# A change to a kernel

A Trainium2 kernel in raw Bass. Each change is traced through the code before it is run; then its result is given, and at the end why.

## The inputs

From the reference program:

~~~python
D_MODEL = 2048
BATCH = 1
SEQ = 256
DEPTH = 2
N_MIXERS = 2
SSD_EXPAND = 2
D_INNER = SSD_EXPAND * D_MODEL
HEAD_DIM = 64
N_HEADS = D_INNER // HEAD_DIM
N_GROUPS = 8
HEADS_PER_GROUP = N_HEADS // N_GROUPS
D_STATE = 128
CONV_WIDTH = 5
CHUNK = 128
D_BC = N_GROUPS * D_STATE
D_XBC = D_INNER + 2 * D_BC
D_IN_PROJ = D_INNER + D_XBC + 2 * N_HEADS
DT_MIN = 1e-3
DT_MAX = 1e-1
A_INIT_MIN = 1.0
A_INIT_MAX = 16.0
POOL_WINDOWS = (2, 4, 8, 16)
N_POOL_GROUPS = len(POOL_WINDOWS)
POOL_GROUP_DIM = D_MODEL // N_POOL_GROUPS
D_FF = 4 * D_MODEL
DEEPNORM_ALPHA = (2.0 * DEPTH) ** 0.25
DEEPNORM_BETA = (8.0 * DEPTH) ** -0.25
LN_EPS = 1e-5
RMS_EPS = 1e-5
N_SSD_LAYERS = (DEPTH + 1) // 2
N_POOL_LAYERS = DEPTH // 2
kernel_name = "bidir_ssd_pool_hybrid_deepnorm"
_drawn_inputs = setup_inputs
def setup_inputs(seed: int = 0) -> dict:
    key = jax.random.key(seed)
    ks = jax.random.split(key, 20)
    f32 = jnp.float32
    nrm = lambda k, shape: jax.random.normal(k, shape, f32)
    x = nrm(ks[0], (BATCH, SEQ, D_MODEL))
    ssd_in_proj = nrm(ks[1], (N_SSD_LAYERS, D_MODEL, D_IN_PROJ)) * D_MODEL ** -0.5
    ssd_conv_w = nrm(ks[2], (N_SSD_LAYERS, CONV_WIDTH, 1, D_XBC)) * CONV_WIDTH ** -0.5
    ssd_conv_b = 0.01 * nrm(ks[3], (N_SSD_LAYERS, D_XBC))
    u_dt = jax.random.uniform(ks[4], (N_SSD_LAYERS, 2, N_HEADS), f32)
    dt0 = jnp.exp(u_dt * (math.log(DT_MAX) - math.log(DT_MIN)) + math.log(DT_MIN))
    dt0 = jnp.maximum(dt0, 1e-4)
    ssd_dt_bias = dt0 + jnp.log(-jnp.expm1(-dt0))
    ssd_A_log = jnp.log(jax.random.uniform(ks[5], (N_SSD_LAYERS, 2, N_HEADS), f32, A_INIT_MIN, A_INIT_MAX))
    ssd_D = 1.0 + 0.1 * nrm(ks[6], (N_SSD_LAYERS, N_HEADS))
    ssd_norm_w = 1.0 + 0.1 * nrm(ks[7], (N_SSD_LAYERS, D_INNER))
    ssd_out_proj = nrm(ks[8], (N_SSD_LAYERS, D_INNER, D_MODEL)) * (D_INNER ** -0.5 * DEEPNORM_BETA)
    pool_w = nrm(ks[9], (N_POOL_LAYERS, N_POOL_GROUPS, POOL_GROUP_DIM, POOL_GROUP_DIM)) * (POOL_GROUP_DIM ** -0.5 * DEEPNORM_BETA)
    pool_b = 0.01 * nrm(ks[10], (N_POOL_LAYERS, N_POOL_GROUPS, POOL_GROUP_DIM))
    pool_scale = 1.0 + 0.1 * nrm(ks[11], (N_POOL_LAYERS, D_MODEL))
    mlp_w1 = nrm(ks[12], (DEPTH, D_MODEL, D_FF)) * D_MODEL ** -0.5
    mlp_w2 = nrm(ks[13], (DEPTH, D_FF, D_MODEL)) * (D_FF ** -0.5 * DEEPNORM_BETA)
    ln_mix_g = 1.0 + 0.1 * nrm(ks[14], (DEPTH, D_MODEL))
    ln_mix_b = 0.01 * nrm(ks[15], (DEPTH, D_MODEL))
    ln_ffn_g = 1.0 + 0.1 * nrm(ks[16], (DEPTH, D_MODEL))
    ln_ffn_b = 0.01 * nrm(ks[17], (DEPTH, D_MODEL))
    return {"x": x, "ssd_in_proj": ssd_in_proj, "ssd_conv_w": ssd_conv_w, "ssd_conv_b": ssd_conv_b,
            "ssd_dt_bias": ssd_dt_bias, "ssd_A_log": ssd_A_log, "ssd_D": ssd_D, "ssd_norm_w": ssd_norm_w,
            "ssd_out_proj": ssd_out_proj, "pool_w": pool_w, "pool_b": pool_b, "pool_scale": pool_scale,
            "mlp_w1": mlp_w1, "mlp_w2": mlp_w2, "ln_mix_g": ln_mix_g, "ln_mix_b": ln_mix_b,
            "ln_ffn_g": ln_ffn_g, "ln_ffn_b": ln_ffn_b}
def setup_inputs(seed=0):
    import zlib
    import numpy as np
    out = dict(_drawn_inputs(seed))
    spreads = {}
    factors = {'ssd_conv_b': 8.0, 'ssd_D': 2.688, 'pool_b': 8.0, 'ln_mix_b': 3.93, 'ln_ffn_b': 4.138}
    for name, (base, spread) in spreads.items():
        noise = np.random.default_rng([zlib.crc32(name.encode()), seed]).standard_normal(out[name].shape)
        drawn = base * np.exp(spread * noise) if base else spread * noise
        out[name] = __import__('jax').numpy.asarray(drawn.astype(out[name].dtype))
    for name, factor in factors.items():
        out[name] = (out[name] * factor).astype(out[name].dtype)
    return out
~~~

## The kernel

This version passes the check below. Parts that the changes do not touch are left out, as marked.

~~~python
from contextlib import ExitStack
import concourse.bass as bass
from concourse import mybir
F32 = mybir.dt.float32
F32R = mybir.dt.float32r
ALU = mybir.AluOpType
ACT = mybir.ActivationFunctionType
P = 128
DM = 2048
T = 256
TT = T // P
DEPTH = 2
DI = 2 * DM
HD = 64
NH = DI // HD
NG = 8
HPG = NH // NG
# ... lines 18 to 20 left out
NB = 512
KT = DM // P
CT = NB // P
XS0, B0, DT0 = DI, 2 * DI, 2 * DI + 2 * NG * P
CH_B = DI // P
CK = 8
CHUNKS = DFF // (CK * P)
WINDOWS = (2, 4, 8, 16)
ALPHA = (2.0 * DEPTH) ** 0.25
# ... lines 30 to 34 left out
SUBK = 2
class Pos:
    def __init__(self, base, step=0, loop=None):
        self.base, self.step, self.loop = base, step, loop
    def __add__(self, k):
        return Pos(self.base + k, self.step, self.loop)
    def times(self, k):
        return Pos(self.base * k, self.step * k, self.loop)
    def half(self):
        assert self.step % 2 == 0
        return Pos(self.base // 2, self.step // 2, self.loop)
    def slot(self, n):
        assert self.step % n == 0
        return self.base % n
    @property
    def n(self):
        return self.base if self.loop is None else self.loop * self.step + self.base
# ... lines 52 to 55 left out
def wait(eng, sem, pos):
    if pos.loop is None and pos.base <= 0:
        return
    eng.wait_ge(sem, pos.n)
# ... lines 60 to 65 left out
Q_D3, S_D3 = Q_SSD + 3 * 8, S_SSD + 3 * 48
Q_M0, S_M0 = Q_D3 + 8, S_D3 + 16
Q_POOL, S_POOL = Q_M0 + 4 + 2 * (CHUNKS - 1), S_M0 + 32 * CHUNKS
# ... lines 69 to 75 stand in the diff
        def sb(name, shape, dt=F32):
            return ctx.enter_context(nc.sbuf_tensor(name, shape, dt))
        def pb(name, shape):
            return ctx.enter_context(nc.psum_tensor(name, shape, F32))
        def sem(name):
            return ctx.enter_context(nc.semaphore(name))
        x = sb("x", [P, TT, DM])
        xt_raw = x[:].rearrange("p t n -> p (t n)").rearrange("p (k n) -> p k n", k=KT)
        xT_both = sb("xT", [P, KT, 2, T], F32R)
        xT = [xT_both[:, :, i, :] for i in range(2)]
        hT = [sb("hTh", [P, CK, T], F32R), sb("hTl", [P, CK, T], F32R)]
        raw = sb("raw", [P, RAW, SUBK, NB])
        whi = sb("whi", [P, RING, SUBK, NB], F32R)
# ... lines 89 to 94 stand in the diff
        gb = area_a[:].rearrange("p (m n) -> p m n", m=2)
        area_b = sb("area_b", [P, 4 * TT * NB])
        quarter = [area_b[:, i * TT * NB:(i + 1) * TT * NB] for i in range(4)]
# ... lines 98 to 103 left out
        psc = area_b[:].rearrange("p (m n) -> p m n", m=2)
# ... lines 105 to 108 left out
        ptmp = area_c[:, 2 * NB:3 * NB]
# ... lines 110 to 116 left out
        bands = area_d[:, 0:4 * TT * T].rearrange("p (w s t) -> p w s t", w=4, s=TT)
# ... lines 118 to 124 left out
        dskip = sb("dskip", [P, NH])
        dtp = sb("dtp", [P, 4])
        ss = sb("ss", [P, TT, 3])
        bst = sb("bst", [P, TT, 4, 6])
        mv = sb("mv", [P, TT, 5])
        acc = [[pb(f"acc{i}{t}", [P, NB]) for t in range(TT)] for i in range(2)]
# ... lines 131 to 136 stand in the diff
        hi_ready, lo_ready, w_used = sem("hi_ready"), sem("lo_ready"), sem("w_used")
        acc_full = [sem(f"acc_full{i}") for i in range(2)]
        acc_free = [[sem(f"acc_free{i}{t}") for t in range(TT)] for i in range(2)]
        xt_in = [sem(f"xt_in_part{c}") for c in range(4)]
        xt_hi, xt_lo, x_in = sem("xt_hi"), sem("xt_lo"), sem("x_in")
        ident_in, const_in, eps_set = sem("ident_in"), sem("const_in"), sem("eps_set")
        scores_set = sem("scores_set")
        tr_done, tr_hi, tr_lo = sem("tr_done"), sem("tr_hi"), sem("tr_lo")
        up_full, up_low, up_free, up_sq, up_hi, up_lo = (
            sem(n) for n in ("up_full", "up_low", "up_free", "up_sq", "up_hi", "up_lo"))
        alt_full = [sem(f"alt_full{i}") for i in range(2)]
        alt_free = [[sem(f"alt_free{i}{t}") for t in range(TT)] for i in range(2)]
        x_scaled, squared = sem("x_scaled"), sem("squared")
        h_tr = [sem(f"h_tr{t}") for t in range(TT)]
        h_hi = [sem(f"h_hi{t}") for t in range(TT)]
        h_lo = [sem(f"h_lo{t}") for t in range(TT)]
        ln_vec = [sem(f"ln_vec{t}") for t in range(TT)]
        ln_root = [sem(f"ln_root{t}") for t in range(TT)]
        ln_act = [sem(f"ln_act{t}") for t in range(TT)]
        x_norm = [sem(f"x_norm{t}") for t in range(TT)]
        q3_gain, x_norm_q3 = sem("q3_gain"), sem("x_norm_q3")
        gb_in = sem("gb_in")
        stored = sem("stored")
        dt_vec, dt_act = sem("dt_vec"), sem("dt_act")
        f_ready, f_saved, col_tr, col_done = (sem(n) for n in ("f_ready", "f_saved", "col_tr", "col_done"))
        cv_tr, cvin_full, pad_set, tap_done, cv_silu = (
            sem(n) for n in ("cv_tr", "cvin_full", "pad_set", "tap_done", "cv_silu"))
        cur_half = sem("cur_half")
        back_tr, xs_out, cur_done, sc_done, sc_out = (
            sem(n) for n in ("back_tr", "xs_out", "cur_done", "sc_done", "sc_out"))
        mask_in = [sem(f"mask_unit{u}_in") for u in range(4)]
        f_in = [sem(f"f_unit{u}_in") for u in range(4)]
        e_exp, m_part, m_done, yd_done = (sem(n) for n in ("e_exp", "m_part", "m_done", "yd_done"))
        xw_done, gy_skip, off_done, off_scaled = (
            sem(n) for n in ("xw_done", "gy_skip", "off_done", "off_scaled"))
        gy_yd, gy_off, gated, sumsq, rooted, inv_root, gy_done = (
            sem(n) for n in ("gy_yd", "gy_off", "gated", "sumsq", "rooted", "inv_root", "gy_done"))
        gy_tr, gy_hi, gy_lo, z_silu = sem("gy_tr"), sem("gy_hi"), sem("gy_lo"), sem("z_silu")
        bands_in, psc_in, bias_scaled, pool_added, pool_bias = (
            sem(n) for n in ("bands_in", "psc_in", "bias_scaled", "pool_added", "pool_bias"))
        pool_alpha = sem("pool_alpha")
# ... lines 178 to 183 left out
        def alt_bank(i, n):
            return Bank(alt[i], alt_free[i], alt_full[i], n, n + 1, n + 1)
# ... lines 186 to 204 left out
        def _(sp):
# ... lines 206 to 231 left out
            sp.wait_ge(xt_lo, 4)
            for t in range(TT):
                sp.dma_start(x[:, t, :], x_rows[:, t, :]).then_inc(x_in, 16)
# ... lines 235 to 251 left out
                for i in range(2):
                    load(Pos(S_POOL + 2 * g + i), pool_w[g][:, SUBK * i:SUBK * (i + 1), :])
            load_mlp(S_M1, 1)
# ... lines 255 to 261 stand in the diff
                    sp.dma_start(out_rows[:, t, cs], x[:, t, cs]).then_inc(stored, 16)
            sp.wait_ge(stored, 16 * TT * 4)
        @block.tensor
        def _(pe):
            def rows(t):
                return slice(t * P, (t + 1) * P)
            def products(lhs, kts, t, q, s, first, last):
# ... lines 269 to 272 left out
                for i, kt in enumerate(kts):
# ... lines 274 to 276 left out
                    hi, lo = whi[:, slot, i % SUBK, :], wlo[:, slot, i % SUBK, :]
# ... lines 278 to 280 left out
                    mm = pe.matmul(dst, lhs[0][:, kt, rows(t)], lo, start=False, stop=end)
                    if t == 1 and i % SUBK == SUBK - 1:
                        mm.then_inc(w_used, 1)
                    elif end:
                        mm.then_inc(bk.full, 1)
# ... lines 286 to 298 left out
            def down(q, s, after=none, kts=range(CK), n=0):
                for t in range(TT):
                    products(hT, kts, t, q, s, True, True)
                    after(2 * n + t)
            def turn_x(first, t, ready, quarters=range(4)):
                for i in quarters:
# ... lines 305 to 307 left out
                    for k in range(CT):
                        mm = pe.transpose(tb[u % 2][:, k * P:(k + 1) * P],
# ... lines 310 to 367 left out
            def score(g):
                pe.wait_ge(cur_done, (g + 1).n)
                wait(pe, gy_lo, g.times(4))
                for t in range(TT):
                    mm = pe.matmul(sbk[1][:, t * T:(t + 1) * T], cur[:, 0, rows(t)], cur[:, 1, :], start=True, stop=True)
                mm.then_inc(sc_done, 1)
            def turn_back(g):
                pe.wait_ge(cv_silu, (g + (4 + 1)).n)
                pe.wait_ge(cvin_full, (g.times(2) + 2 * (4 + 1)).n)
                for t in range(TT):
                    for j in range(CT):
                        mm = pe.transpose(tb[t][:, j * P:(j + 1) * P], cv[:, j, rows(t)], ident[:])
                mm.then_inc(back_tr, 1)
            def diag(g, u):
# ... lines 382 to 386 left out
                for h in range(4):
                    cs = slice((4 * hh + h) * HD, (4 * hh + h + 1) * HD)
                    mm = pe.matmul(sbk[0][:, cs], unit[u][:, 0, h, :], xs[:, t, cs], start=True, stop=True)
# ... lines 390 to 397 left out
            def turn_gy(g):
                pe.wait_ge(gy_done, (g.times(2) + 2).n)
                pe.wait_ge(gy_off, (g.times(2) + 2).n)
                for b in range(2):
                    for k in range(2):
                        for t in range(TT):
                            ch = 2 * b + k
                            mm = pe.transpose(sbk[b][:, (2 * k + t) * P:(2 * k + t + 1) * P],
# ... lines 406 to 431 left out
            def turn_cols(k):
                if k == 2:
# ... lines 434 to 437 left out
                    for t in range(TT):
                        mm = pe.transpose(tb[0][:, (2 + t) * P:(3 + t) * P], dtw[:, 4, rows(t)], ident[:])
                    mm.then_inc(col_tr, 1)
# ... lines 441 to 447 left out
            with pe.Fori(0, 3) as c:
# ... lines 449 to 454 left out
                for n in range(4):
                    down(q + (2 + n), s + (16 + 4 * n), lambda k: chain(ge, 4 + k), n=n)
# ... lines 457 to 463 stand in the diff
                if LAST_SSD.get(k, 7) < 7:
                    chain(g7, LAST_SSD[k])
                if k == 5:
                    turn_gy(g7)
            for n in range(4):
                down(Pos(Q_D3 + n), Pos(S_D3 + 2 * n), last_ssd, range(0, 4), n)
# ... lines 470 to 472 left out
            def up(u, s):
                for i in range(KT // SUBK):
# ... lines 475 to 481 left out
                    for m in range(CT):
                        for j in range(SUBK):
                            kt = SUBK * i + j
                            end = kt == KT - 1
                            mm = pe.matmul(up_banks[u.slot(2)][m][:, 0:T], wlo[:, slot, j, m * P:(m + 1) * P],
# ... lines 487 to 491 left out
            def first_chunk(q, s, u, n, first_group):
                wide_renewed(q, s, *first_group)
                wide(q + 1, s + 8, lambda k: turn_h(u, k) if k < TT else None)
                for t in range(TT):
                    pe.wait_ge(h_lo[t], (u + 1).n)
                    products(hT, range(0, 4), t, q + 2, s + 16, True, False)
                    turn_h(u + 1, t)
                for t in range(TT):
                    pe.wait_ge(h_lo[t], (u + 2).n)
                    products(hT, range(4, 8), t, q + 2, s + 18, False, True)
                down(q + 3, s + 20)
                for i in range(2):
                    down(alt_bank(i, n), s + (24 + 4 * i))
            def mlp_chunk(q, s, u, n, last=False):
# ... lines 506 to 522 left out
                else:
                    for i in range(2):
                        down(alt_bank(i, n), s + (24 + 4 * i))
            def mlp(q0, s0, layer, i, first):
                u0, v0, n0, last = 2 * layer, 2 * (CHUNKS - 1) * layer, CHUNKS * layer, CHUNKS - 1
                first_chunk(Pos(q0), Pos(s0), Pos(u0), Pos(n0), (first, x_ready(i)))
                with pe.Fori(0, CHUNKS - 2) as c:
                    mlp_chunk(Pos(q0 + 4, 2, c), Pos(s0 + 32, 32, c), Pos(v0, 2, c), Pos(n0 + 1, 1, c))
# ... lines 531 to 553 stand in the diff
            for i in range(2):
                for t in range(TT):
                    pe.wait_ge(alt_free[i][t], CHUNKS)
# ... lines 557 to 559 left out
            for g, (q, s, kts) in enumerate(pool_groups):
                if g < 3:
                    pool_x(g + 1)
                pe.wait_ge(tr_lo, 8 + 2 * g + 2)
# ... lines 564 to 571 left out
        def _(act):
            def split_hi(s):
# ... lines 574 to 576 left out
                act.copy(whi[:, s.slot(RING)], raw[:, r]).then_inc(hi_ready, 1)
# ... lines 578 to 591 left out
            def out_of_psum(q, t, s_end, dst, func, width=NB):
                full(q, t, s_end)
                act.activation(dst, acc[q.slot(2)][t][:, 0:width], func).then_inc(acc_free[q.slot(2)][t], 1)
            def hi_x(first, t, quarters=range(4)):
# ... lines 596 to 603 stand in the diff
                act.wait_ge(cv_tr, (k + 1).n)
                for t in range(TT):
                    act.copy(cvin[:, :, PAD + t * P:PAD + (t + 1) * P],
                             tb[t][:].rearrange("p (j n) -> p j n", j=CT)).then_inc(cvin_full, 1)
# ... lines 608 to 610 left out
            def decay(g, u):
                t, hh = u // 2, u % 2
                act.wait_ge(f_in[u], (g + 1).times(32).n)
                for d in range(2):
                    for h in range(4):
                        ex = act.activation(unit[u][:, d, h, :], unit[u][:, d, h, :], ACT.Exp,
                                            bias=cols[:, t, bass.ds(g.times(HPG).n + d * NH + 4 * hh + h, 1)])
# ... lines 618 to 630 left out
            def chain(g, k, zq=None, z_end=None):
# ... lines 632 to 666 left out
                elif k == 7:
# ... lines 668 to 672 left out
                    for t in range(TT):
                        act.wait_ge(sumsq, (g.times(2) + (t + 1)).n)
                        act.activation(ss[:, t, 1:2], ss[:, t, 0:1], ACT.Sqrt, bias=eps[:],
                                       scale=1.0 / NB).then_inc(rooted, 1)
# ... lines 677 to 692 left out
            def z_group(q, s, g, before):
# ... lines 694 to 696 left out
                for i in range(4):
                    split_hi(s + (8 + i))
                for k in range(1, 4):
# ... lines 700 to 706 stand in the diff
                    act.wait_ge(dt_vec, 4)
                    act.activation(dtw[:, 3, :], dtw[:, 1, :], ACT.Ln).then_inc(dt_act, 1)
                    act.wait_ge(dt_vec, 9)
# ... lines 710 to 712 left out
                    act.activation(dtw[0:h, 4, 0:P], f[0:h, 0:P], ACT.Exp, scale=-1.0,
                                   bias=f[0:h, P - 1:P]).then_inc(dt_act, 1)
                    act.activation(dtw[h:P, 4, 0:P], f[h:P, P:T], ACT.Exp, scale=-1.0,
                                   bias=f[h:P, P:P + 1]).then_inc(dt_act, 1)
                    act.activation(dtw[0:h, 4, P:T], f[0:h, P:T], ACT.Exp).then_inc(dt_act, 1)
                    act.activation(dtw[h:P, 4, P:T], f[h:P, 0:P], ACT.Exp).then_inc(dt_act, 1)
                elif k == 2:
                    act.wait_ge(col_tr, 1)
                    act.copy(cols[:], tb[0][:].rearrange("p (k n) -> p k n", k=4)).then_inc(col_done, 1)
            def scale_x(t):
                act.wait_ge(x_in, 16 * TT)
                act.activation(x[:, t, :], x[:, t, :], ACT.Copy, scale=ALPHA).then_inc(x_scaled, 1)
            for c in range(4):
                act.wait_ge(xt_in[c], 16)
                act.copy(xT[0][:, CT * c:CT * (c + 1), :], xt_raw[:, CT * c:CT * (c + 1), :]).then_inc(xt_hi, 1)
# ... lines 728 to 782 left out
            def norm(i, t):
# ... lines 784 to 786 left out
                for j in range(4):
                    cs = slice(j * NB, (j + 1) * NB)
                    act.activation(x[:, t, cs], x[:, t, cs], ACT.Identity, bias=mv[:, t, 4:5],
                                   scale=mv[:, t, 3:4]).then_inc(ln_act[t], 1)
            def quick_norm(i):
                act.wait_ge(ln_vec[1], LN_BASE[1][i] + 5)
                act.activation(mv[:, 1, 2:3], mv[:, 1, 1:2], ACT.Sqrt, bias=eps[:]).then_inc(ln_root[1], 1)
                act.wait_ge(ln_vec[1], LN_BASE[1][i] + 8)
                act.activation(x[:, 1, 3 * NB:], x[:, 1, 3 * NB:], ACT.Identity, bias=mv[:, 1, 4:5],
                               scale=mv[:, 1, 3:4]).then_inc(ln_act[1], 4)
# ... lines 797 to 814 left out
            def hi_h(u, t):
                act.wait_ge(h_tr[t], (u + 1).n)
                kt = CT * u.slot(2)
                act.copy(hT[0][:, kt:kt + CT, t * P:(t + 1) * P],
                         tb[t][:].rearrange("p (k n) -> p k n", k=CT)).then_inc(h_hi[t], 1)
            def first_chunk(q, s, u):
                hidden(q, s + 8, u, 0)
                for i in range(4):
                    split_hi(s + (8 + i))
                hidden(q, s + 8, u, 1)
                def second(k):
                    if k < 2:
                        hi_h(u, k)
                    else:
                        hidden(q + 1, s + 16, u + 1, k - 2)
                blocks(s + 8, 2, 4, second)
                for t in range(TT):
                    for i in range(2):
                        split_hi(s + (20 + 2 * t + i))
                    hi_h(u + 1, t)
                blocks(s + 20, 3, 4)
# ... lines 836 to 842 left out
            def hi_up(u):
                for h in range(2):
                    kt = CT * u.slot(2) + 2 * h
                    act.wait_ge(up_sq, (u.times(2) + (h + 1)).n)
                    act.copy(hT[0][:, kt:kt + 2, :], hr_up[:, 2 * h:2 * h + 2, :]).then_inc(up_hi, 1)
# ... lines 848 to 862 left out
            def mlp(q0, s0, layer):
                v0, last = 2 * (CHUNKS - 1) * layer, CHUNKS - 1
                first_chunk(Pos(q0), Pos(s0), Pos(2 * layer))
                with act.Fori(0, CHUNKS - 2) as c:
                    mlp_chunk(Pos(s0 + 32, 32, c), Pos(v0, 2, c))
                mlp_chunk(Pos(s0 + 32 * last), Pos(v0 + 2 * (last - 1)), last=True)
            act.wait_ge(yd_done, 4 * NG)
            renew_x(0, Pos(S_M0), 0)
            mlp(Q_M0, S_M0, 0)
# ... lines 872 to 883 stand in the diff
            hi_pool(1)
            hi_pool(2)
# ... lines 886 to 893 left out
        def _(dve):
            def split_lo(s):
                r, slot = s.slot(RAW), s.slot(RING)
                dve.wait_ge(hi_ready, (s + 1).n)
                dve.tensor_tensor(wlo[:, slot], raw[:, r], whi[:, slot].bitcast(F32), ALU.subtract).then_inc(lo_ready, 1)
# ... lines 899 to 912 left out
            def lo_of(dst, src, hi, done):
                dve.tensor_tensor(dst, src, hi.bitcast(F32), ALU.subtract).then_inc(done, 1)
# ... lines 915 to 922 stand in the diff
                cs, free = slice(n * NB, (n + 1) * NB), bk.free[t]
                if first:
                    dve.scalar_tensor_tensor(x[:, t, cs], x[:, t, cs], ALPHA, bk.tiles[t][:],
                                             ALU.mult, ALU.add).then_inc(free, 1)
                else:
                    dve.tensor_tensor(x[:, t, cs], x[:, t, cs], bk.tiles[t][:], ALU.add).then_inc(free, 1)
# ... lines 929 to 931 left out
            def stats(t, n):
                dve.bn_stats(bst[:, t, n, :], x[:, t, n * NB:(n + 1) * NB]).then_inc(ln_vec[t], 1)
            def down(q, s, n, after=none, subs=4, first=False, norm=False, done=0):
                def both(t):
                    add_x(q, s + subs, t, n, first, norm)
                    after(2 * n + t)
                blocks(s, 1, subs, both, done)
            def set_pads():
                dve.memset(cvin[:, :, 0:PAD], 0.0).then_inc(pad_set, 1)
                dve.memset(cvin[:, :, PAD + T:PAD + T + PAD], 0.0).then_inc(pad_set, 1)
# ... lines 942 to 955 left out
            def gy_low(g):
                for k in range(CT):
                    dve.wait_ge(gy_hi, (g.times(CT) + 2 * (k // 2 + 1)).n)
                    kt = CT * g.slot(2) + k
# ... lines 960 to 1032 left out
            def dt_steps(k):
# ... lines 1034 to 1056 left out
                for t in range(TT):
                    for fwd in (True, False):
                        part = slice(0, h) if fwd else slice(h, P)
                        ts = slice(t * P, (t + 1) * P)
# ... lines 1061 to 1070 left out
            def mean_var(i, t):
                dve.wait_ge(ln_vec[t], LN_BASE[t][i] + 4)
                dve.bn_aggr(mv[:, t, 0:2], bst[:, t].rearrange("p j n -> p (j n)")).then_inc(ln_vec[t], 1)
            def factors(i, t):
# ... lines 1075 to 1077 left out
                dve.scalar_tensor_tensor(mv[:, t, 4:5], mv[:, t, 0:1], -1.0, mv[:, t, 3:4],
                                         ALU.mult, ALU.mult).then_inc(ln_vec[t], 1)
            def gains(i, t, quarters=range(3)):
                dve.wait_ge(gb_in, 32 * (i + 1))
                for j in quarters:
                    cs = slice(j * NB, (j + 1) * NB)
                    dve.wait_ge(ln_act[t], 4 * i + j + 1)
                    dve.tensor_tensor(x[:, t, cs], x[:, t, cs], gb[:, 0, cs], ALU.mult).then_inc(ln_vec[t], 1)
            def quick_norm(i):
                def centre(j):
                    cs = slice(j * NB, (j + 1) * NB)
                    dve.scalar_tensor_tensor(x[:, 1, cs], x[:, 1, cs], mv[:, 1, 0:1], gb[:, 0, cs],
                                             ALU.subtract, ALU.mult).then_inc(ln_vec[1], 1)
                mean_var(i, 1)
                dve.wait_ge(gb_in, 32 * (i + 1))
                dve.wait_ge(ln_vec[1], LN_BASE[1][i] + 5)
                centre(0)
                dve.wait_ge(ln_root[1], i + 1)
                dve.reciprocal(mv[:, 1, 3:4], mv[:, 1, 2:3]).then_inc(ln_vec[1], 1)
                dve.wait_ge(ln_vec[1], LN_BASE[1][i] + 7)
                dve.scalar_tensor_tensor(mv[:, 1, 4:5], mv[:, 1, 0:1], -1.0, mv[:, 1, 3:4],
                                         ALU.mult, ALU.mult).then_inc(ln_vec[1], 1)
                for j in range(3):
                    cs = slice(j * NB, (j + 1) * NB)
                    if j > 0:
                        centre(j)
# ... lines 1104 to 1109 stand in the diff
                early = len(adds) > 2
                if early:
# ... lines 1112 to 1133 left out
                split_lo(s + 7)
                gains(i, 1, (2, 3))
                for j in range(4):
                    lo_x(first, 1, j)
            def lo_h(u, t):
                dve.wait_ge(h_hi[t], (u + 1).n)
# ... lines 1140 to 1158 stand in the diff
                    dve.wait_ge(up_low, (u.times(CT) + (m + 1)).n)
                    dve.tensor_tensor(hr_up[:, m, :], src[:, 0:T], low[:, m, :], ALU.add).then_inc(up_free, 1)
                    if m % 2 == 1:
                        h = hr_up[:, m - 1:m + 1, :]
                        dve.wait_ge(up_free, (u.times(CT) + (m + 1)).n)
                        dve.scalar_tensor_tensor(h, h, 0.0, h, ALU.max, ALU.mult).then_inc(up_sq, 1)
            def lo_up(u):
                for h in range(2):
                    kt = CT * u.slot(2) + 2 * h
                    dve.wait_ge(up_hi, (u.times(2) + (h + 1)).n)
                    lo_of(hT[1][:, kt:kt + 2, :], hr_up[:, 2 * h:2 * h + 2, :], hT[0][:, kt:kt + 2, :], up_lo)
            def mlp_chunk(q, s, u, n, last=False):
# ... lines 1171 to 1185 left out
                if last:
                    for i in range(4):
                        split_lo(s + (28 + i))
                    adds = [lambda t, i=i: add_x(alt_bank(i, n), s + (28 + 4 * i), t, 2 + i, False, True) for i in range(2)]
                    for add in adds:
                        add(0)
                    return adds
                for i in range(2):
# ... lines 1194 to 1200 stand in the diff
            dve.memset(scores[:], 0.0).then_inc(scores_set, 1)
            dve.memset(eps[:], EPS).then_inc(eps_set, 1)
            for pair in range(2):
# ... lines 1204 to 1208 left out
            for c in range(4):
                part = (slice(None), slice(CT * c, CT * (c + 1)))
                dve.wait_ge(xt_hi, c + 1)
                lo_of(xT[1][part], xt_raw[part], xT[0][part], xt_lo)
                split_lo(Pos(S_B0 + 2 * c))
# ... lines 1214 to 1220 stand in the diff
            split_lo(Pos(S_DT + 8))
            split_lo(Pos(S_DT + 9))
            dve.wait_ge(pad_set, 2)
# ... lines 1224 to 1261 left out
            for n in range(4):
                if n < 2:
                    split_lo(Pos(S_D3 + 12 + 2 * n))
                    split_lo(Pos(S_D3 + 13 + 2 * n))
                adds[n](0)
            renew_x(0, Pos(S_M0), 0, adds)
            adds = mlp(Q_M0, S_M0, 0)
# ... lines 1269 to 1275 stand in the diff
            gains(1, 0)
            adds[0](1)
# ... lines 1278 to 1284 stand in the diff
                wait(dve, pool_added, Pos(4 * t + g))
                dve.tensor_tensor(ptmp, acc[q.slot(2)][t][:], psc[:, 0, cs], ALU.mult).then_inc(
# ... lines 1287 to 1293 stand in the diff
            lo_pool(0)
            for g in range(1, 4):
                split_lo(Pos(S_POOL + 2 * g))
                split_lo(Pos(S_POOL + 2 * g + 1))
# ... lines 1298 to 1309 left out
            quick_norm(3)
        @block.gpsimd
        def _(pool):
            for dst, name in ((convw, "conv_w"), (convb, "conv_b"),
                              (normw, "norm_w")):
# ... lines 1315 to 1320 stand in the diff
                    pool.dma_start(gb[:, m, :], a[name][i].partition_broadcast(P)).then_inc(gb_in, 16)
            def weigh(g, t):
                pool.wait_ge(xs_out, (g.times(2) + (t + 1)).n)
                w = cols[:, 2, bass.ds(g.times(HPG).n + t * NH, HPG)].unsqueeze(2).to_broadcast([P, HPG, HD])
                pool.tensor_tensor(xw[:, t, :].rearrange("p (h c) -> p h c", h=HPG),
                                   xs[:, t, :].rearrange("p (h c) -> p h c", h=HPG), w, ALU.mult).then_inc(xw_done, 1)
            def skip(g, t):
# ... lines 1328 to 1330 left out
                pool.tensor_tensor(gy[:, t, :].rearrange("p (h c) -> p h c", h=HPG),
                                   xs[:, t, :].rearrange("p (h c) -> p h c", h=HPG), w, ALU.mult).then_inc(gy_skip, 1)
# ... lines 1333 to 1359 left out
            load_gb(0)
            pool.wait_ge(yd_done, 4 * NG)
            pool.dma_start(bands[:], a["bands"]).then_inc(bands_in, 16)
# ... lines 1363 to 1403 stand in the diff
    from concourse.bass_utils import run_bass_kernel_spmd
    s, l = np.arange(P)[:, None], np.arange(P)[None, :]
    masks = np.where(np.stack([s <= l, s >= l], axis=1), 0.0, MASKED).astype(np.float32)
    masks = np.repeat(masks[:, :, None, :], 4, axis=2)
    bands = np.zeros((T, len(WINDOWS), T), np.float32)
    for i, w in enumerate(WINDOWS):
        for t in range(T):
            lo, hi = max(t - w // 2, 0), min(t - w // 2 + w, T)
            bands[lo:hi, i, t] = np.float32(1.0) / np.float32(hi - lo)
            bands[t, i, t] -= 1.0
    bands = bands.reshape(TT, P, len(WINDOWS), T).transpose(1, 2, 0, 3)
    def by_channel(v):
        return np.asarray(v).reshape(-1, P).T
    d = {k: np.asarray(v) for k, v in inputs.items()}
    arrays = {
        "x": d["x"][0], "xt": d["x"][0].T.reshape(KT, P, T).transpose(1, 0, 2).reshape(P, KT * T), "in_proj": d["ssd_in_proj"][0], "out_proj": d["ssd_out_proj"][0],
        "pool_w": d["pool_w"][0], "w1": d["mlp_w1"], "w2": d["mlp_w2"],
        "conv_w": d["ssd_conv_w"][0, :, 0, :].reshape(TAPS, -1, P).transpose(2, 1, 0),
        "conv_b": by_channel(d["ssd_conv_b"][0]), "norm_w": by_channel(d["ssd_norm_w"][0]),
        "dt_bias": d["ssd_dt_bias"][0].reshape(P, 1), "a_log": d["ssd_A_log"][0].reshape(P, 1),
# ... lines 1424 to 1429 stand in the diff
    nc = bacc.Bacc("TRN2", target_bir_lowering=False, num_devices=1)
    aps = {k: nc.dram_tensor(f"in_{k}", v.shape, mybir.dt.from_np(v.dtype), kind="ExternalInput").ap()
           for k, v in arrays.items()}
    out = nc.dram_tensor("out", (T, DM), F32, kind="ExternalOutput").ap()
# ... lines 1434 to 1436 left out
~~~

## The check

Each version is built for the chip and then run in the instruction-level simulator with its race detector on. The run must end, and the outputs must be finite and agree with the reference within bounds. A version can fail by a data race, a semaphore race, a deadlock, NaN or inf, wrong values, a read of memory that it has not written, or a refusal by the build. The simulator fills memory that was never written with NaN and refuses most reads of bytes that still belong to an earlier tile. The race detector takes semaphore waits and drains, with what follows from them, as order. Queue order serves between TensorE's matmuls and transposes, except in the row-tile case below; on another engine it does not order a compute instruction's write after an earlier compute instruction's read, whatever the distance. It also counts as data races, when nothing orders them, two engines on one PSUM bank and 32-partition quadrant, reads included; two matmuls from different row tiles of one tiling mode into one bank and quadrant; and two Pool instructions in which different Q7 cores both read or both write the same 16 partitions, the cores being counted from each operand's start partition. A wait on an engine's compute instruction covers its earlier compute instructions. Most reads of SBUF or PSUM bytes last written under another tensor's name are refused, padding included.

## Change 1, to the kernel above

~~~diff
--- before.py
+++ after.py
@@ -69,7 +69,7 @@
 Q_M1, S_M1 = Q_POOL + 4, S_POOL + 8
 LAST_SSD = {0: 4, 2: 5, 3: 6, 4: 7}
 TURN_BACK = 2
-NORMED = [[0, 4, 8, 12, 16], [0, 4, 7, 11, 14]]
+NORMED = [[0, 4, 4, 8, 12], [0, 4, 4, 8, 11]]
 LN_BASE = [[0, 11, 22, 33], [0, 11, 21, 32]]
 def build(nc, a, out):
     with ExitStack() as ctx:
@@ -89,6 +89,7 @@
         wlo = sb("wlo", [P, RING, SUBK, NB], F32R)
         ident = sb("ident", [P, P])
         eps = sb("eps", [P, 1])
+        lnb = sb("lnb", [P, 2, KT])
         warm = sb("warm", [P, 1])
         area_a = sb("area_a", [P, 2 * NG * T])
         bcT = area_a[:].rearrange("p (m g t) -> p m g t", m=2, g=NG)
@@ -131,6 +132,7 @@
         tb = [pb(f"tb{i}", [P, NB]) for i in range(2)]
         sbk = [pb(f"sbk{i}", [P, NB]) for i in range(2)]
         alt = [tb, sbk]
+        mix = tb + sbk
         up_banks = [acc[0] + acc[1], tb + sbk]
         fscr = nc.dram_tensor("f_scratch", (P, T), F32).ap()
         raw_in = [sem(f"raw_in{r}") for r in range(RAW)]
@@ -255,7 +257,7 @@
             for t in range(TT):
                 for i in range(4):
                     if t == 1 and i == 3:
-                        sp.wait_ge(x_norm_q3, 2)
+                        sp.wait_ge(x_norm_q3, 1)
                     else:
                         sp.wait_ge(x_norm[t], NORMED[t][3] + i + 1)
                     cs = slice(i * NB, (i + 1) * NB)
@@ -457,7 +459,7 @@
                 wide(q + 6, s + 32)
                 wide_z(q + 7, s + 40, go, ge)
             def x_ready(i):
-                return lambda t, j: pe.wait_ge(x_norm[t], NORMED[t][i] + j + 1)
+                return lambda t, j: pe.wait_ge(ln_vec[t], LN_BASE[t][i] + 8 + j)
             g7 = Pos(7)
             pe.wait_ge(gy_lo, 4 * 7)
             def last_ssd(k):
@@ -531,23 +533,20 @@
                 mlp_chunk(Pos(q0 + 2 + 2 * last), Pos(s0 + 32 * last), Pos(v0 + 2 * (last - 1)), Pos(n0 + last), last=True)
             mlp(Q_M0, S_M0, 0, 0, 0)
             def pool_x(g):
-                pe.wait_ge(x_norm[0], NORMED[0][1] + g + 1)
-                if g < 3:
-                    pe.wait_ge(x_norm[1], NORMED[1][1] + g + 1)
-                else:
-                    pe.wait_ge(x_norm_q3, 1)
+                pe.wait_ge(ln_vec[0], LN_BASE[0][1] + 8 + g)
+                pe.wait_ge(ln_act[1], 4 + g + 1)
                 halo = WINDOWS[-1] // 2
                 for u in (2 * g, 2 * g + 1):
-                    pe.wait_ge(tr_lo, 8 + u - 1)
+                    pe.wait_ge(tr_lo, 8 + u - 3)
                     for k in range(2):
                         ch = 2 * u + k
                         lhs = [x[:, t, ch * P:(ch + 1) * P] for t in range(TT)]
                         col = k * T
-                        pe.matmul(tb[u % 2][:, col:col + P + halo], lhs[0], bands[:, g, 0, 0:P + halo],
+                        pe.matmul(mix[u % 4][:, col:col + P + halo], lhs[0], bands[:, g, 0, 0:P + halo],
                                   start=True, stop=False)
-                        pe.matmul(tb[u % 2][:, col + P - halo:col + P + halo], lhs[1],
+                        pe.matmul(mix[u % 4][:, col + P - halo:col + P + halo], lhs[1],
                                   bands[:, g, 1, P - halo:P + halo], start=False, stop=False)
-                        mm = pe.matmul(tb[u % 2][:, col + P + halo:col + T], lhs[1], bands[:, g, 1, P + halo:T],
+                        mm = pe.matmul(mix[u % 4][:, col + P + halo:col + T], lhs[1], bands[:, g, 1, P + halo:T],
                                        start=False, stop=True)
                     mm.then_inc(tr_done, 1)
             pe.wait_ge(bands_in, 16)
@@ -596,8 +595,11 @@
                 for i in quarters:
                     u = first + 4 * t + i
                     act.wait_ge(tr_done, u + 1)
-                    act.copy(xT[0][:, CT * i:CT * (i + 1), t * P:(t + 1) * P],
-                             tb[u % 2][:].rearrange("p (k n) -> p k n", k=CT)).then_inc(tr_hi, 1)
+                    for k in range(CT):
+                        kt = CT * i + k
+                        hi = act.activation(xT[0][:, kt, t * P:(t + 1) * P], tb[u % 2][:, k * P:(k + 1) * P],
+                                            ACT.Identity, bias=lnb[:, first // 16, kt:kt + 1])
+                    hi.then_inc(tr_hi, 1)
             def pj_evac(q, s_end, t):
                 out_of_psum(q, t, s_end, pj[:, t, :], ACT.Copy)
             def cvin_fill(k):
@@ -700,7 +702,7 @@
                     chain(g, k, q, s + 8)
             def dt_steps(k):
                 if k == 0:
-                    act.wait_ge(const_in, 16 * 6)
+                    act.wait_ge(const_in, 16 * 7)
                     act.wait_ge(dt_vec, 1)
                     act.activation(dtw[:, 0, :], dtw[:, 0, :], ACT.Exp, scale=-1.0).then_inc(dt_act, 1)
                     act.activation(dtp[:, 2:3], dtp[:, 1:2], ACT.Exp).then_inc(dt_act, 1)
@@ -872,12 +874,17 @@
             norm(1, 0)
             for i in range(4):
                 split_hi(Pos(S_POOL + i))
-            quick_norm(1)
+            act.wait_ge(ln_vec[1], LN_BASE[1][1] + 5)
+            act.activation(mv[:, 1, 2:3], mv[:, 1, 1:2], ACT.Sqrt, bias=eps[:]).then_inc(ln_root[1], 1)
+            for j in range(4):
+                cs = slice(j * NB, (j + 1) * NB)
+                act.wait_ge(ln_vec[1], LN_BASE[1][1] + 7 + j)
+                act.activation(x[:, 1, cs], x[:, 1, cs], ACT.Copy, scale=mv[:, 1, 3:4]).then_inc(ln_act[1], 1)
             def hi_pool(g):
                 for u in (2 * g, 2 * g + 1):
                     act.wait_ge(tr_done, 8 + u + 1)
                     act.copy(xT[0][:, 2 * u:2 * u + 2, :],
-                             tb[u % 2][:].rearrange("p (k n) -> p k n", k=2)).then_inc(tr_hi, 1)
+                             mix[u % 4][:].rearrange("p (k n) -> p k n", k=2)).then_inc(tr_hi, 1)
             hi_pool(0)
             split_hi(Pos(S_POOL + 4))
             split_hi(Pos(S_POOL + 5))
@@ -915,8 +922,12 @@
             def lo_x(first, t, i):
                 u = first + 4 * t + i
                 dve.wait_ge(tr_hi, u + 1)
-                part = (slice(None), slice(CT * i, CT * (i + 1)), slice(t * P, (t + 1) * P))
-                lo_of(xT[1][part], tb[u % 2][:].rearrange("p (k n) -> p k n", k=CT), xT[0][part], tr_lo)
+                for k in range(CT):
+                    kt, ts = CT * i + k, slice(t * P, (t + 1) * P)
+                    lo = dve.scalar_tensor_tensor(xT[1][:, kt, ts], tb[u % 2][:, k * P:(k + 1) * P],
+                                                  lnb[:, first // 16, kt:kt + 1], xT[0][:, kt, ts].bitcast(F32),
+                                                  ALU.add, ALU.subtract)
+                lo.then_inc(tr_lo, 1)
             def add_x(q, s_end, t, n, first=False, norm=False):
                 full(q, t, s_end)
                 bk = bank(q)
@@ -1104,6 +1115,19 @@
                         dve.wait_ge(ln_vec[1], LN_BASE[1][i] + 8 + j)
                     dve.scalar_tensor_tensor(x[:, 1, cs], x[:, 1, cs], mv[:, 1, 3:4], gb[:, 1, cs],
                                              ALU.mult, ALU.add).then_inc(x_norm[1], 1)
+            def quick_gain():
+                def centre(j):
+                    cs = slice(j * NB, (j + 1) * NB)
+                    dve.scalar_tensor_tensor(x[:, 1, cs], x[:, 1, cs], mv[:, 1, 0:1], gb[:, 0, cs],
+                                             ALU.subtract, ALU.mult).then_inc(ln_vec[1], 1)
+                mean_var(1, 1)
+                dve.wait_ge(gb_in, 32 * 2)
+                dve.wait_ge(ln_vec[1], LN_BASE[1][1] + 5)
+                centre(0)
+                dve.wait_ge(ln_root[1], 2)
+                dve.reciprocal(mv[:, 1, 3:4], mv[:, 1, 2:3]).then_inc(ln_vec[1], 1)
+                for j in range(1, 4):
+                    centre(j)
             def renew_x(i, s, first, adds):
                 mean_var(i, 0)
                 factors(i, 0)
@@ -1140,19 +1164,21 @@
                 kt = CT * u.slot(2)
                 part = (slice(None), slice(kt, kt + CT), slice(t * P, (t + 1) * P))
                 lo_of(hT[1][part], tb[t][:].rearrange("p (k n) -> p k n", k=CT), hT[0][part], h_lo[t])
-            def first_chunk(q, s, u, n):
-                for i in range(4):
-                    split_lo(s + (8 + i))
+            def first_chunk(q, s, u, n, i):
+                for i_ in range(4):
+                    split_lo(s + (8 + i_))
                 blocks(s + 8, 2, 4, lambda k: lo_h(u, k) if k < 2 else None)
                 for t in range(TT):
-                    for i in range(2):
-                        split_lo(s + (20 + 2 * t + i))
+                    for m in range(2):
+                        split_lo(s + (20 + 2 * t + m))
                     lo_h(u + 1, t)
+                for t in range(TT):
+                    dve.wait_ge(x_norm[t], NORMED[t][i + 1])
                 for t in range(TT):
                     add_x(q + 2, s + 20, t, 0, True)
                 down(q + 3, s + 20, 1, first=True)
-                for i in range(2):
-                    down(alt_bank(i, n), s + (24 + 4 * i), 2 + i, first=True)
+                for m in range(2):
+                    down(alt_bank(m, n), s + (24 + 4 * m), 2 + m, first=True)
             def square_up(u):
                 for m in range(CT):
                     src = up_banks[u.slot(2)][m]
@@ -1194,7 +1220,7 @@
                     down(alt_bank(i, n), s + (24 + 4 * i), 2 + i)
             def mlp(q0, s0, layer):
                 u0, v0, n0, last = 2 * layer, 2 * (CHUNKS - 1) * layer, CHUNKS * layer, CHUNKS - 1
-                first_chunk(Pos(q0), Pos(s0), Pos(u0), Pos(n0))
+                first_chunk(Pos(q0), Pos(s0), Pos(u0), Pos(n0), 2 * layer)
                 with dve.Fori(0, CHUNKS - 2) as c:
                     mlp_chunk(Pos(q0 + 4, 2, c), Pos(s0 + 32, 32, c), Pos(v0, 2, c), Pos(n0 + 1, 1, c))
                 return mlp_chunk(Pos(q0 + 2 + 2 * last), Pos(s0 + 32 * last), Pos(v0 + 2 * (last - 1)), Pos(n0 + last), last=True)
@@ -1214,7 +1240,7 @@
                 split_lo(Pos(S_B0 + 2 * c + 1))
             for i in range(8):
                 split_lo(Pos(S_DT + i))
-            dve.wait_ge(const_in, 16 * 6)
+            dve.wait_ge(const_in, 16 * 7)
             dve.wait_ge(w_used, S_DT + 2)
             dve.tensor_scalar(dtv, acc[Q_DT % 2][0][:, 0:T], dtp[:, 0:1], None, ALU.add).then_inc(
                 acc_free[Q_DT % 2][0], 1)
@@ -1269,7 +1295,7 @@
             def lo_pool(g):
                 for u in (2 * g, 2 * g + 1):
                     dve.wait_ge(tr_hi, 8 + u + 1)
-                    lo_of(xT[1][:, 2 * u:2 * u + 2, :], tb[u % 2][:].rearrange("p (k n) -> p k n", k=2),
+                    lo_of(xT[1][:, 2 * u:2 * u + 2, :], mix[u % 4][:].rearrange("p (k n) -> p k n", k=2),
                           xT[0][:, 2 * u:2 * u + 2, :], tr_lo)
             mean_var(1, 0)
             factors(1, 0)
@@ -1278,7 +1304,7 @@
             for i in range(2):
                 split_lo(Pos(S_POOL + i))
             adds[1](1)
-            quick_norm(1)
+            quick_gain()
             def pooled(g, t):
                 q, cs = Pos(Q_POOL + g), slice(g * NB, (g + 1) * NB)
                 full(q, t, Pos(S_POOL + 2 * g + 2))
@@ -1287,7 +1313,7 @@
                     acc_free[q.slot(2)][t], 1)
                 dve.wait_ge(pool_bias, 2 * g + t + 1)
                 dve.wait_ge(acc_free[q.slot(2)][t], (q.half() + 1).n)
-                dve.tensor_tensor(x[:, t, cs], x[:, t, cs], ptmp, ALU.add).then_inc(pool_added, 1)
+                dve.scalar_tensor_tensor(x[:, t, cs], x[:, t, cs], ALPHA, ptmp, ALU.mult, ALU.add).then_inc(pool_added, 1)
                 dve.wait_ge(pool_added, 4 * t + g + 1)
                 stats(t, g)
             dve.wait_ge(psc_in, 32)
@@ -1315,6 +1341,7 @@
                 pool.dma_start(dst[:], a[name]).then_inc(const_in, 16)
             pool.dma_start(dtp[:, 0:1], a["dt_bias"]).then_inc(const_in, 16)
             pool.dma_start(dtp[:, 1:2], a["a_log"]).then_inc(const_in, 16)
+            pool.dma_start(lnb[:], a["ln_b_rows"]).then_inc(const_in, 16)
             pool.dma_start(dskip[:], a["d_skip"].partition_broadcast(P)).then_inc(const_in, 16)
             def load_gb(i):
                 for m, name in enumerate(("ln_g", "ln_b")):
@@ -1363,41 +1390,50 @@
             pool.wait_ge(gy_tr, NG)
             for m, name in enumerate(("pool_scale", "pool_b")):
                 pool.dma_start(psc[:, m, :], a[name].partition_broadcast(P)).then_inc(psc_in, 16)
-            def offsets(i):
-                for t in range(TT if i in (0, 2) else 1):
+            def gain_q3(i):
+                cs = slice(3 * NB, DM)
+                pool.wait_ge(gb_in, 32 * (i + 1))
+                pool.wait_ge(ln_act[0], 4 * (i + 1))
+                pool.tensor_tensor(x[:, 0, cs], x[:, 0, cs], gb[:, 0, cs], ALU.mult).then_inc(ln_vec[0], 1)
+            def offsets(i, first):
+                gain_q3(i)
+                pool.wait_ge(tr_lo, first + 8)
+                for t in range(TT):
                     for j in range(4):
                         cs = slice(j * NB, (j + 1) * NB)
-                        if j == 3 and t == 0:
-                            pool.wait_ge(ln_act[t], 4 * (i + 1))
-                            pool.tensor_tensor(x[:, t, cs], x[:, t, cs], gb[:, 0, cs], ALU.mult).then_inc(ln_vec[t], 1)
-                        pool.wait_ge(ln_vec[t], LN_BASE[t][i] + 8 + j)
                         pool.tensor_tensor(x[:, t, cs], x[:, t, cs], gb[:, 1, cs], ALU.add).then_inc(x_norm[t], 1)
-                if i in (1, 3):
-                    cs = slice(3 * NB, DM)
-                    pool.wait_ge(ln_act[1], 4 * (i + 1))
-                    pool.tensor_tensor(x[:, 1, cs], x[:, 1, cs], gb[:, 0, cs], ALU.mult).then_inc(q3_gain, 1)
-                    pool.wait_ge(q3_gain, (i + 1) // 2)
-                    pool.tensor_tensor(x[:, 1, cs], x[:, 1, cs], gb[:, 1, cs], ALU.add).then_inc(x_norm_q3, 1)
-                if i < 3:
-                    for t in range(TT):
-                        pool.wait_ge(x_norm[t], NORMED[t][i + 1])
-                    if i == 1:
-                        pool.wait_ge(x_norm_q3, 1)
-                    load_gb(i + 1)
-            offsets(0)
+                for t in range(TT):
+                    pool.wait_ge(x_norm[t], NORMED[t][i + 1])
+                load_gb(i + 1)
+            offsets(0, 0)
             pool.wait_ge(psc_in, 32)
             pool.tensor_tensor(psc[:, 1, :], psc[:, 1, :], psc[:, 0, :], ALU.mult).then_inc(bias_scaled, 1)
-            offsets(1)
             pool.wait_ge(bias_scaled, 1)
+            pool.tensor_scalar(psc[:, 1, :], psc[:, 1, :], 1.0 / ALPHA, None, ALU.mult).then_inc(bias_scaled, 1)
+            pool.wait_ge(bias_scaled, 2)
+            pool.wait_ge(gb_in, 32 * 2)
+            pool.tensor_tensor(psc[:, 1, :], psc[:, 1, :], gb[:, 1, :], ALU.add).then_inc(bias_scaled, 1)
+            gain_q3(1)
+            pool.wait_ge(ln_vec[0], LN_BASE[0][1] + 11)
+            pool.wait_ge(ln_vec[1], LN_BASE[1][1] + 10)
+            pool.wait_ge(bias_scaled, 3)
+            load_gb(2)
             for g in range(4):
+                pool.wait_ge(tr_done, 8 + 2 * g + 2)
                 for t in range(TT):
                     cs = slice(g * NB, (g + 1) * NB)
-                    pool.wait_ge(tr_done, 8 + 2 * g + 2)
-                    pool.tensor_scalar(x[:, t, cs], x[:, t, cs], ALPHA, None, ALU.mult).then_inc(pool_alpha, 1)
-                    pool.wait_ge(pool_alpha, 2 * g + t + 1)
                     pool.tensor_tensor(x[:, t, cs], x[:, t, cs], psc[:, 1, cs], ALU.add).then_inc(pool_bias, 1)
-            offsets(2)
-            offsets(3)
+            offsets(2, 16)
+            gain_q3(3)
+            for j in range(4):
+                cs = slice(j * NB, (j + 1) * NB)
+                pool.wait_ge(ln_vec[0], LN_BASE[0][3] + 8 + j)
+                pool.tensor_tensor(x[:, 0, cs], x[:, 0, cs], gb[:, 1, cs], ALU.add).then_inc(x_norm[0], 1)
+            cs = slice(3 * NB, DM)
+            pool.wait_ge(ln_act[1], 4 * 4)
+            pool.tensor_tensor(x[:, 1, cs], x[:, 1, cs], gb[:, 0, cs], ALU.mult).then_inc(q3_gain, 1)
+            pool.wait_ge(q3_gain, 1)
+            pool.tensor_tensor(x[:, 1, cs], x[:, 1, cs], gb[:, 1, cs], ALU.add).then_inc(x_norm_q3, 1)
 def kernel(**inputs):
     import numpy as np
     import concourse.bacc as bacc
@@ -1424,6 +1460,7 @@
         "d_skip": d["ssd_D"][0], "pool_scale": d["pool_scale"][0], "pool_b": d["pool_b"][0].reshape(DM),
         "ln_g": np.stack([d["ln_mix_g"][0], d["ln_ffn_g"][0], d["ln_mix_g"][1], d["ln_ffn_g"][1]]),
         "ln_b": np.stack([d["ln_mix_b"][0], d["ln_ffn_b"][0], d["ln_mix_b"][1], d["ln_ffn_b"][1]]),
+        "ln_b_rows": np.stack([by_channel(v) for v in d["ln_mix_b"]], axis=1),
         "ident": np.eye(P, dtype=np.float32), "masks": masks, "bands": bands,
     }
     arrays = {k: np.ascontiguousarray(v) for k, v in arrays.items()}
~~~

### Trace

1. The hunks in order.
- `NORMED` becomes `[[0, 4, 4, 8, 12], [0, 4, 4, 8, 11]]`, so LN 1 adds no `x_norm`.
- New SBUF `lnb` [P, 2, KT]; `mix` names PSUM banks tb0, tb1, sbk0, sbk1.
- SP store: the wait on `x_norm_q3` goes from 2 to 1.
- `x_ready`: PE waits `ln_vec[t]` instead of `x_norm[t]`.
- `pool_x`: waits `ln_vec[0]`, `ln_act[1]`, `tr_lo` at `8 + u - 3`; writes four banks.
- `hi_x` and `lo_x`: four instructions each, with the bias from `lnb`.
- `const_in` waits go to 112.
- LN 1, t=1: ACT scales per quarter; DVE runs `quick_gain`.
- `hi_pool` and `lo_pool` read `mix`.
- DVE `first_chunk` waits `x_norm` before adding.
- `pooled` multiplies by ALPHA.
- Pool: `lnb` DMA; `offsets` is split, with a new `gain_q3`; `psc` is rescaled.
- Host: `ln_b_rows`.

2. Constants. The `const_in` DMAs are convw, convb, normw, dt_bias, a_log, lnb and dskip: seven, giving 112, which both printed waits ask for. `lnb` costs 128 bytes per partition. Its host array stacks two [128, 16] arrays on axis 1, giving [128, 2, 16], the tile's shape. `first // 16` is 0 for first=0 and 1 for first=16, matching the two rows of `ln_mix_b`. It is written before `dt_steps` passes its wait, long before `hi_x`. Closed.

3. Operands in `hi_x` and `lo_x`. ACT reads PSUM with a [P,1] SBUF bias and writes SBUF. DVE has one PSUM tensor, one SBUF tensor and a pointer scalar from SBUF, all starting at partition 0. The Trainium skill's PSUM page permits one PSUM tensor input. The result is (tb + b) - hi, the low part. `hi.then_inc(tr_hi, 1)` and `lo.then_inc(tr_lo, 1)` sit on the last of four, and a wait on an engine's compute instruction covers its earlier compute instructions. Totals stay eight per turn. Legal.

4. Does `offsets(0, 0)` add the offset too early or lock up? It waits `tr_lo >= 8`, the last low part of the turn, so PE's reads of x and DVE's gains on x are done. It gives `x_norm[0]` = 4 and `x_norm[1]` = 4. DVE `first_chunk(..., 0)` waits `NORMED[t][1]` = 4 on both. Nothing in the transposes needs `x_norm` any more, so no cycle appears. For `offsets(2, 16)` the wait is 24 (8 + 8 pool + 8), and `x_norm` reaches 8 = `NORMED[t][3]`. Closed.

5. The LN 1, t=1 counts. `LN_BASE[1][1]` = 11. Four stats reach 15, `bn_aggr` 16 (+5), centre(0) 17 (+6), reciprocal 18 (+7), centre 1..3 give 19, 20, 21 (+8..+10). The next base is 21. ACT quarter j waits +7+j: j=0 at 18 (centre 0 and reciprocal), j=3 at 21. All these increments come from DVE in queue order. `ln_act[1]` goes 4 to 8, and `pool_x(g)` waits 5 + g. Those agree.

6. The four banks of `pool_x`. For u=0 the wait is `tr_lo >= 5`, u=3 waits 8, u=4 waits 9, which is `lo_pool` of u=0 done, the previous tenant of mix[0]; u=7 waits 12, u=3 done. The first tenants are the last MLP chunk's alt banks. DVE's `adds[0](1)` and `adds[1](1)` precede `quick_gain`, and `pool_x(0)` waits `ln_act[1] >= 5`, which follows from DVE's +7. So the sbk reads end first. Closed for the banks.

7. The `ln_vec[0]` counts, LN 0. Base 0: four stats, `bn_aggr` to 5, the factor steps to 7, since `x_ready` and the old `offsets` both take +8+j as gain j done. DVE `gains` covers `quarters=range(3)` by default for t=0 (call `gains(1, 0)`); Pool makes quarter 3. That is 8, 9, 10 and 11, total 11 = `LN_BASE[0][1]`.

8. Is the order of those four increments fixed? Before the change, Pool's loop ran `pool.wait_ge(ln_vec[t], LN_BASE[t][i] + 8 + j)` for j = 0, 1, 2 before reaching j == 3. Pool's `then_inc(ln_vec[t], 1)` therefore came after the count was 10, so it could only be the eleventh. After the change, `gain_q3` reads:
`pool.wait_ge(gb_in, 32 * (i + 1))`, `pool.wait_ge(ln_act[0], 4 * (i + 1))`, then `tensor_tensor(...).then_inc(ln_vec[0], 1)`.
Neither wait speaks of the DVE gains.

9. Does `ln_act[0] >= 4` imply the gains through ACT? ACT's `norm(i, t)` runs four activations in its loop, with no wait printed inside it; what precedes the loop (784 to 786 left out) is one set of waits before all four and cannot wait for a gain, since gain j waits `ln_act[t] >= 4 * i + j + 1`, an increment of that very loop. So ACT may finish quarter 3 with no gain done. `gb_in >= 32` is a DMA count and orders nothing with DVE. Pool's increment can then be the 8th, 9th, 10th or 11th.

10. Who waits on values between? PE's `x_ready(0)`: `pe.wait_ge(ln_vec[t], LN_BASE[t][i] + 8 + j)`. For t=0, j=0 this is 8. It can be met by DVE's gain 0 or by Pool's quarter-3 gain. If Pool's comes first, PE transposes x[:, 0, 0:512] while DVE's `gains` rewrites it. Likewise j=2 waits 10, which gains 0 and 1 with Pool's increment satisfy without gain 2. Only j=3 (11) needs all four. The Trainium skill's overview says engines run in parallel and synchronise only through semaphores, so timing gives no order here.

11. Could another order rescue it? Pool's earlier work before `offsets(0, 0)` includes `psc_in` DMAs and waits such as `gy_tr >= NG`, all SSD-phase events; those cannot depend on DVE's gains of LN 0. Lines 1363 on are printed in full, and `gain_q3(0)` is the first thing after them. No order exists.

12. The same shape repeats: `pool_x(g)` waits `LN_BASE[0][1] + 8 + g` while `gain_q3(1)` is unordered with `gains(1, 0)`; LN 2 again through `x_ready`; and for LN 3 Pool itself waits `LN_BASE[0][3] + 8 + j` right after its own increment, so +8 needs no DVE gain at all.

13. Remaining places. `psc` becomes b·scale/ALPHA + ln_b, and `pooled` forms ALPHA·(x + psc) + ptmp, equal to the old ALPHA·(x + ln_b) + b·scale + ptmp. `load_gb(2)` waits `ln_vec[0]` +11, `ln_vec[1]` +10 and `bias_scaled` 3, so all readers of gb are past. `x_norm_q3` is now raised once, and SP waits 1. `x_norm[1]` for the tail ends at 8 + 3 = 11, as `NORMED[1][4]`.

14. Weighing. Arithmetic, counts, banks and operands hold. The fault is that Pool's increment of `ln_vec[0]` lost the wait that made it last, while PE now waits on the intermediate values. The first meeting is LN 0, the wait on 8 in `turn_x`. On a usual schedule DVE's gain 0 comes first and the values would be right, but the wait can be met by either engine's increment, which is a semaphore race on every schedule; the data race on x quarter 0 is its consequence. The forecast is a semaphore race on `ln_vec[0]`.

Verdict before the run: it fails with a semaphore race (chance of passing: 9 in 100).

### Result

The version failed with a semaphore race.

~~~text
SemaphoreRace: Pool (I-12117) increments semaphore 147:ln_vec0 from 9 to 10 and is not ordered after PE (I-3437)'s wait for it >= 8, which can be met by DVE (I-10797) (incremented it to 8) and also by this update: on hardware the wait may pass after either.
~~~

## Trying a fix

Steps 8 to 10 found this fault. Pool I-12117 is `gain_q3(0)`, raising `ln_vec[0]` from 9 to 10 rather than to 11; DVE I-10797 is gain 0, and PE I-3437 waits for 8. This repair makes Pool's increment eleventh in every call.

~~~diff
--- before.py
+++ after.py
@@ -1395,4 +1395,5 @@
                 pool.wait_ge(gb_in, 32 * (i + 1))
                 pool.wait_ge(ln_act[0], 4 * (i + 1))
+                pool.wait_ge(ln_vec[0], LN_BASE[0][i] + 10)
                 pool.tensor_tensor(x[:, 0, cs], x[:, 0, cs], gb[:, 0, cs], ALU.mult).then_inc(ln_vec[0], 1)
             def offsets(i, first):
~~~

`LN_BASE[0][i] + 10` is reached only with DVE's gains 0, 1 and 2, so Pool's increment follows all that the waits on +8 to +10 counted, in LN 0 to 3. Those gains themselves wait only for `ln_act[0]` and `gb_in`, and DVE's work ahead of them does not wait for Pool's increment of the same call, so no cycle appears. The old loop held the same order. The remaining risk is a second fault behind this one, in `quick_gain`, the four pool banks or a left-out line; the recounts of these close. Chance of passing: 87 in 100.

The patched version passed the check.

The pass confirms that one wait before Pool's multiply in `gain_q3` ends the race; the patched version was not run on a chip. It cures all four calls, and no other printed place needs it. That DVE makes its three t=0 gains in LN 2 and 3 without waiting for Pool's quarter-3 gain of the same LN rests on left-out lines, which the pass supports. Given up is the overlap of Pool's quarter-3 gain with DVE's gains, though their quarters of x are disjoint.

## Why change 1 failed

The deciding rule: an increment that a wait did not count, but that could meet it in place of one that it counted, is safe only when it is ordered after the wait or after the increments that the wait counted. The message applies it in saying that the wait can be met by either update.

Before the change Pool's own waits for 8, 9 and 10 supplied that order, and PE waited on `x_norm[0]`, which Pool alone raised.

A chip could be harmed (not run). The Trainium skill's overview says engines synchronise only through semaphores, so PE could transpose x before DVE has applied the gain.

The trace in hindsight. Steps 8 to 10 decided it, and they hold: the dropped waits on 8, 9 and 10, Pool's increment free to be any of the 8th to 11th, and PE waiting on 8.

Step 9 leaned on left-out lines of `norm`, but argued soundly that a gain cannot precede the loop it waits for.

The pattern of step 12, in `pool_x`, LN 2 and the tail, is not reported by the message. The patched version removes it as well, since every one of those increments goes through `gain_q3`. It keeps the arithmetic, bank and operand changes that steps 2 to 6 and 13 closed.

To carry over. When a change drops waits before an increment on a semaphore that another engine also raises, check whether those waits fixed the increment's place in the count, and list every wait on an intermediate value.
